# A change to a kernel

A Trainium2 kernel in Tile. Each change is traced through the code before it is run; then its result is given, and at the end why.

## The reference

~~~python
import numpy as np
def setup_inputs():
    return {
        "x": np.random.randn(8192, 8192).astype(np.float32),
        "k": 1,
    }
def reference(x: np.ndarray, k: int) -> np.ndarray:
    return np.rot90(x, k)
import numpy as _np_drawn
_drawn = setup_inputs
def setup_inputs():
    _np_drawn.random.seed(146725708)
    return _drawn()
~~~

## The kernel

This version passes the check below.

~~~python
import copy
import concourse.bass as bass
import concourse.tile as tile
from concourse import mybir
P = 128
R = 1024
T = R // P
W = 4096
G = 4
J = W // (G * P)
CH = G * P
F = G * R
SLOTS = T * J - 1
END = T // 2
H = 2
LAND = 2
OUTS = 3
LINE = 1024
HEAD = 224
def whole_reads(nc):
    for fn in nc.m.functions:
        for block in fn.blocks:
            for n, ins in enumerate(block.instructions):
                if not isinstance(ins, mybir.InstDMACopy):
                    continue
                src = ins.ins[0]
                ap = [list(d) for d in src.ap]
                if len(ap) == 3 and ap[2][0] == 1 and ap[1][0] == ap[2][1]:
                    ap = [ap[0], [1, 1], [1, ap[1][1] * ap[2][1]]]
                    block.instructions[n] = copy.replace(
                        ins,
                        ins=[copy.replace(src, ap=ap)],
                        ant_dge_precooked=False,
                    )
def slot(kk, t, j):
    at = t * J + j if kk % 2 == 0 else J + t + j * T
    return (at + kk // 2 * (J + 1)) % SLOTS
def kernel_body(tc: tile.TileContext, x: bass.AP, k: bass.AP, out: bass.AP):
    nc = tc.nc
    assert k == 1, f"only k=1 supported, got {k}"
    nc.at_finalize(whole_reads)
    N, M = x.shape
    dt = x.dtype
    macros = [(r0, c0) for r0 in range(0, N, R) for c0 in range(0, M, W)]
    KK = len(macros)
    n_out = KK * J
    n_load = KK * T
    assert T == J
    outs = [(kk, range(T), [j]) for kk in range(KK - 1) for j in range(J)]
    wide = T // END
    for t in range(0, T, END):
        for j in range(0, J, wide):
            outs.append((KK - 1, range(t, t + END), range(j, j + wide)))
    assert len(outs) == n_out
    order = [(kk, a, b) for kk in range(KK) for a in range(T) for b in range(J)]
    for i, (kk, t, j) in enumerate(order):
        if i >= SLOTS:
            pk, pj, pt = order[i - SLOTS]
            assert slot(kk, t, j) == slot(pk, pt, pj)
    with tc.tile_critical():
        head = nc.alloc_sbuf_tensor("head", [P, HEAD], dt)
        ident, scratch = head[:, :P], head[:, P : P + 1]
        bufs = [nc.alloc_sbuf_tensor(f"buf{i}", [P, F], dt) for i in range(LAND + OUTS)]
        ring = nc.alloc_sbuf_tensor("ring", [P, SLOTS * CH], dt)
        for b in bufs:
            assert nc.lookup_mloc(b).addr % LINE == 0
        ps = [
            nc.alloc_psum_tensor(f"ps{h}", [P, F // H], mybir.dt.float32)
            for h in range(H)
        ]
        s_id = nc.alloc_semaphore("s_id")
        s_land = [nc.alloc_semaphore(f"s_land{i}") for i in range(LAND + OUTS)]
        s_store = [nc.alloc_semaphore(f"s_store{i}") for i in range(LAND + OUTS)]
        s_rev = nc.alloc_semaphore("s_rev")
        s_first = nc.alloc_semaphore("s_first")
        s_half = nc.alloc_semaphore("s_half")
        s_ev = nc.alloc_semaphore("s_ev")
        def load_buf(m):
            if m < T:
                return m % (LAND + OUTS)
            return LAND + 2 if m == T else (m - T - 1) % LAND
        def out_buf(n):
            e = n - (n_out - J)
            if e < 0:
                return LAND + (n + 1) % OUTS
            ends = [load_buf(n_load - 2)]
            ends += [LAND + (n_out - J + i + 1) % OUTS for i in range(OUTS)]
            ends += [load_buf(n_load - 1)]
            return ends[e % len(ends)]
        pieces, rev = {}, {}
        done = 0
        for m in range(n_load):
            kk, t = divmod(m, T)
            got = []
            if m >= T:
                full = (s_half, H * (m - T + 1))
                first = (s_first, m - T + 2)
            else:
                full = None
                first = (s_first, 1) if t == T - 1 else None
            begin = wide if kk == KK - 1 else 1
            cuts = [0, begin, J - 1, J] if t == T - 1 else [0, J - 1, J]
            if m < T - 1:
                cuts = [0, J]
            for lo, hi in zip(cuts[:-1], cuts[1:]):
                got.append((lo, hi, first if hi == J else full if lo == 0 else None))
                done += 1
                for j in range(lo, hi):
                    rev[m, j] = done
            pieces[m] = got
        def runs(kk, t, lo, hi):
            at = [slot(kk, t, j) for j in range(lo, hi)]
            i = 0
            while i < len(at):
                n = 1
                step = at[i + 1] - at[i] if i + 1 < len(at) else 1
                if step > 0:
                    while i + n < len(at) and at[i + n] - at[i + n - 1] == step:
                        n += 1
                else:
                    step = 1
                yield lo + i, n, at[i], step
                i += n
        def load(e, m):
            r0, c0 = macros[m // T]
            b = load_buf(m)
            e.dma_start(
                out=bufs[b][:], in_=x[r0 + m % T * P : r0 + (m % T + 1) * P, c0 : c0 + W]
            ).then_inc(s_land[b], 16)
        def uses_before(n_or_m, buf):
            return sum(buf(i) == buf(n_or_m) for i in range(n_or_m))
        for m in range(LAND + OUTS):
            load(nc.sync, m)
        with nc.Block() as block:
            @block.gpsimd
            def _(e):
                e.memset(ident, 0.0).then_inc(s_id, 1)
                e.wait_ge(s_id, 1)
                e.affine_select(
                    out=ident,
                    in_=ident,
                    compare_op=mybir.AluOpType.not_equal,
                    fill=1.0,
                    base=0,
                    pattern=[[-1, P]],
                    channel_multiplier=1,
                ).then_inc(s_id, 1)
            @block.sync
            def _(e):
                for m in range(LAND + OUTS, n_load):
                    last = [i for i in range(m) if load_buf(i) == load_buf(m)]
                    e.wait_ge(s_rev, rev[last[-1], J - 1])
                    load(e, m)
                for b in range(LAND + OUTS):
                    n = sum(out_buf(i) == b for i in range(n_out))
                    if n:
                        e.wait_ge(s_store[b], 16 * n)
            @block.vector
            def _(e):
                for m in range(n_load):
                    kk, t = divmod(m, T)
                    b = load_buf(m)
                    a = bufs[b][:].rearrange("p (j c) -> p j c", c=CH)
                    e.wait_ge(s_land[b], 16 * (uses_before(m, load_buf) + 1))
                    for lo, hi, wait in pieces[m]:
                        if wait:
                            e.wait_ge(*wait)
                        for j, n, at, step in runs(kk, t, lo, hi):
                            v = ring[:, at * CH : (at + (n - 1) * step + 1) * CH]
                            i = e.tensor_copy(
                                out=bass.AP(
                                    tensor=v.tensor,
                                    offset=v.offset,
                                    ap=[v.ap[0], [step * CH, n], [1, CH]],
                                ),
                                in_=a[:, j : j + n, ::-1],
                            )
                        i.then_inc(s_rev, 1)
            @block.tensor
            def _(e):
                seen = {}
                def wait(sem, n):
                    if seen.get(sem, 0) < n:
                        seen[sem] = n
                        e.wait_ge(sem, n)
                e.wait_ge(s_id, 2)
                for n, (kk, ts, js) in enumerate(outs):
                    blocks = [(j, g) for j in reversed(js) for g in range(G)]
                    half = len(blocks) // H
                    rows = len(ts) * P
                    def transpose(t, b):
                        j, g = blocks[b]
                        if n:
                            wait(s_ev, H * (n - 1) + b // half + 1)
                        wait(s_rev, rev[kk * T + t, j])
                        at = slot(kk, t, j) * CH + g * P
                        f = b % half * rows + (t - ts[0]) * P
                        i = e.transpose(
                            ps[b // half][:, f : f + P], ring[:, at : at + P], ident
                        )
                        if t == ts[-1] and b % half == half - 1:
                            i.then_inc(s_half, 1)
                        elif t == ts[0] and b == len(blocks) - 1:
                            i.then_inc(s_first, 1)
                    order = [(t, b) for b in range(len(blocks)) for t in ts]
                    if js[0] == 0:
                        order.sort()
                    for t, b in order:
                        transpose(t, b)
            @block.scalar
            def _(e):
                e.wait_ge(s_id, 2)
                e.copy(scratch, ident[:, :1])
                for n, (kk, ts, js) in enumerate(outs):
                    r0, c0 = macros[kk]
                    rows = len(ts) * P
                    b = out_buf(n)
                    for h in range(H):
                        if h == 0:
                            stores = uses_before(n, out_buf)
                            loads = [i for i in range(n_load) if load_buf(i) == b]
                            if stores:
                                e.wait_ge(s_store[b], 16 * stores)
                            elif loads:
                                e.wait_ge(s_rev, rev[loads[-1], J - 1])
                        e.wait_ge(s_half, H * n + h + 1)
                        e.copy(
                            bufs[b][:, h * F // H : (h + 1) * F // H], ps[h][:]
                        ).then_inc(s_ev, 1)
                    top = M - c0 - (js[-1] + 1) * CH
                    e.wait_ge(s_ev, H * (n + 1))
                    e.dma_start(
                        out=out[
                            top : top + len(js) * CH, r0 + ts[0] * P : r0 + ts[0] * P + rows
                        ].rearrange("(g m) f -> m g f", m=P),
                        in_=bufs[b][:].rearrange("m (g f) -> m g f", f=rows),
                    ).then_inc(s_store[b], 16)
_INS = ['x', 'k']
_OUTS = [((8192, 8192), 'float32')]
_NUMBERS = {'k': 1}
def kernel(**inputs):
    import numpy as _np
    import concourse.bacc as _bacc
    import concourse.tile as _tile
    from concourse import mybir as _mybir
    from concourse.bass_utils import run_bass_kernel_spmd as _run
    nc = _bacc.Bacc("TRN2", target_bir_lowering=False, num_devices=1)
    arrays, args = {}, []
    for name in _INS:
        if name in _NUMBERS:
            args.append(_NUMBERS[name])
            continue
        a = _np.ascontiguousarray(inputs[name])
        if a.dtype.kind in "iu":
            a = a.astype(_np.int64)
        arrays[f"in_{name}_dram"] = a
        args.append(nc.dram_tensor(f"in_{name}_dram", a.shape, _mybir.dt.from_np(a.dtype), kind="ExternalInput").ap())
    for i, (shape, dtype) in enumerate(_OUTS):
        dt = _mybir.dt.from_np(_np.dtype(dtype))
        args.append(nc.dram_tensor(f"out_{i}_dram", shape, dt, kind="ExternalOutput").ap())
    with _tile.TileContext(nc) as tc:
        kernel_body(tc, *args)
    r = _run(nc, [arrays], core_ids=[0])
    got = tuple(r.results[0][f"out_{i}_dram"] for i in range(len(_OUTS)))
    return got[0]
~~~

## The check

Each version is built for the chip and then run in the instruction-level simulator with its race detector on. The run must end, and the outputs must be finite and agree with the reference within bounds. A version can fail by a data race, a semaphore race, a deadlock, NaN or inf, wrong values, a read of memory that it has not written, or a refusal by the build. The simulator fills memory that was never written with NaN and refuses most reads of bytes that still belong to an earlier tile. Tile gives a tile its slot at its first write; tiles of one tag take their slots in the order in which the code first writes them, while other ready work may be reordered; a deadlock over slots is found when the kernel is built.

## Change 1, to the kernel above

~~~diff
--- before.py
+++ after.py
@@ -15,6 +15,9 @@
 H = 2
 LAND = 2
 OUTS = 3
+FEW = 28
+SPLIT = 4
+EIGHTH = 32
 LINE = 1024
 HEAD = 224
 def whole_reads(nc):
@@ -52,6 +55,20 @@
         for j in range(0, J, wide):
             outs.append((KK - 1, range(t, t + END), range(j, j + wide)))
     assert len(outs) == n_out
+    kk, ts, js = outs.pop()
+    ends = [js[-1], js[0]]
+    assert len(js) == 2 and END * P * H * G == F
+    few = [(ends[0], i * 2 * FEW, FEW) for i in range(H * G)]
+    rest = [(ends[0], H * G * 2 * FEW, CH - H * G * 2 * FEW)]
+    outs.append((kk, ts, js, [few[:G], few[G:]]))
+    outs.append((kk, ts, js, [[(ends[1], g * P, P) for g in range(G)], rest]))
+    n_out += 1
+    n_few = n_out - 2
+    def halves(n):
+        if len(outs[n]) == 4:
+            return outs[n][3]
+        blocks = [(j, g * P, P) for j in reversed(outs[n][2]) for g in range(G)]
+        return [blocks[: len(blocks) // H], blocks[len(blocks) // H :]]
     order = [(kk, a, b) for kk in range(KK) for a in range(T) for b in range(J)]
     for i, (kk, t, j) in enumerate(order):
         if i >= SLOTS:
@@ -75,16 +92,17 @@
         s_first = nc.alloc_semaphore("s_first")
         s_half = nc.alloc_semaphore("s_half")
         s_ev = nc.alloc_semaphore("s_ev")
+        s_few = nc.alloc_semaphore("s_few")
         def load_buf(m):
             if m < T:
                 return m % (LAND + OUTS)
             return LAND + 2 if m == T else (m - T - 1) % LAND
         def out_buf(n):
-            e = n - (n_out - J)
+            e = n - (KK * J - J)
             if e < 0:
                 return LAND + (n + 1) % OUTS
             ends = [load_buf(n_load - 2)]
-            ends += [LAND + (n_out - J + i + 1) % OUTS for i in range(OUTS)]
+            ends += [LAND + (KK * J - J + i + 1) % OUTS for i in range(OUTS)]
             ends += [load_buf(n_load - 1)]
             return ends[e % len(ends)]
         pieces, rev = {}, {}
@@ -151,8 +169,28 @@
                     last = [i for i in range(m) if load_buf(i) == load_buf(m)]
                     e.wait_ge(s_rev, rev[last[-1], J - 1])
                     load(e, m)
+                kk, ts, js, _ = outs[n_few]
+                b = out_buf(n_few)
+                top = M - macros[kk][1] - (js[-1] + 1) * CH
+                left = macros[kk][0] + ts[0] * P
+                rows = len(ts) * P
+                e.wait_ge(s_ev, H * (n_few + 1))
+                for at in (0, EIGHTH):
+                    for d in range(SPLIT):
+                        first = top + at // EIGHTH * FEW + d
+                        e.dma_start(
+                            out=bass.AP(
+                                tensor=out.tensor,
+                                offset=out[first : first + 1, left : left + 1].offset,
+                                ap=[[SPLIT * M, FEW // SPLIT], [2 * FEW * M, H * G], [1, rows]],
+                            ),
+                            in_=bufs[b][at + d : at + FEW : SPLIT].rearrange(
+                                "m (g f) -> m g f", f=rows
+                            ),
+                        ).then_inc(s_few, 16)
+                e.wait_ge(s_few, 16 * 2 * SPLIT)
                 for b in range(LAND + OUTS):
-                    n = sum(out_buf(i) == b for i in range(n_out))
+                    n = sum(out_buf(i) == b and i != n_few for i in range(n_out))
                     if n:
                         e.wait_ge(s_store[b], 16 * n)
             @block.vector
@@ -184,57 +222,77 @@
                         seen[sem] = n
                         e.wait_ge(sem, n)
                 e.wait_ge(s_id, 2)
-                for n, (kk, ts, js) in enumerate(outs):
-                    blocks = [(j, g) for j in reversed(js) for g in range(G)]
-                    half = len(blocks) // H
+                for n, (kk, ts, js, *_) in enumerate(outs):
+                    parts = halves(n)
                     rows = len(ts) * P
-                    def transpose(t, b):
-                        j, g = blocks[b]
+                    def transpose(t, h, b):
+                        j, off, width = parts[h][b]
                         if n:
-                            wait(s_ev, H * (n - 1) + b // half + 1)
+                            wait(s_ev, H * (n - 1) + h + 1)
                         wait(s_rev, rev[kk * T + t, j])
-                        at = slot(kk, t, j) * CH + g * P
-                        f = b % half * rows + (t - ts[0]) * P
-                        i = e.transpose(
-                            ps[b // half][:, f : f + P], ring[:, at : at + P], ident
-                        )
-                        if t == ts[-1] and b % half == half - 1:
+                        at = slot(kk, t, j) * CH + off
+                        f = b * rows + (t - ts[0]) * P
+                        v = ring[:, at : at + width]
+                        if n == n_few:
+                            v = bass.AP(
+                                tensor=v.tensor,
+                                offset=v.offset,
+                                ap=[v.ap[0], [FEW, 2], [1, EIGHTH]],
+                            )
+                            width = 2 * EIGHTH
+                        i = e.transpose(ps[h][:width, f : f + P], v, ident)
+                        if t == ts[-1] and b == len(parts[h]) - 1:
                             i.then_inc(s_half, 1)
-                        elif t == ts[0] and b == len(blocks) - 1:
+                        elif t == ts[0] and h == H - 1 and b == len(parts[h]) - 1:
                             i.then_inc(s_first, 1)
-                    order = [(t, b) for b in range(len(blocks)) for t in ts]
+                    order = [
+                        (t, h, b) for h in range(H) for b in range(len(parts[h])) for t in ts
+                    ]
                     if js[0] == 0:
                         order.sort()
-                    for t, b in order:
-                        transpose(t, b)
+                    for t, h, b in order:
+                        transpose(t, h, b)
             @block.scalar
             def _(e):
                 e.wait_ge(s_id, 2)
                 e.copy(scratch, ident[:, :1])
-                for n, (kk, ts, js) in enumerate(outs):
+                for n, (kk, ts, js, *_) in enumerate(outs):
                     r0, c0 = macros[kk]
+                    parts = halves(n)
                     rows = len(ts) * P
                     b = out_buf(n)
                     for h in range(H):
                         if h == 0:
-                            stores = uses_before(n, out_buf)
+                            before = uses_before(n, out_buf)
                             loads = [i for i in range(n_load) if load_buf(i) == b]
-                            if stores:
-                                e.wait_ge(s_store[b], 16 * stores)
+                            if before:
+                                e.wait_ge(s_store[b], 16 * before)
                             elif loads:
                                 e.wait_ge(s_rev, rev[loads[-1], J - 1])
                         e.wait_ge(s_half, H * n + h + 1)
+                        width = 2 * EIGHTH if n == n_few else parts[h][0][2]
+                        f = len(parts[h]) * rows
                         e.copy(
-                            bufs[b][:, h * F // H : (h + 1) * F // H], ps[h][:]
+                            bufs[b][:width, h * F // H : h * F // H + f], ps[h][:width, :f]
                         ).then_inc(s_ev, 1)
+                    if n == n_few:
+                        continue
                     top = M - c0 - (js[-1] + 1) * CH
+                    col = r0 + ts[0] * P
                     e.wait_ge(s_ev, H * (n + 1))
-                    e.dma_start(
-                        out=out[
-                            top : top + len(js) * CH, r0 + ts[0] * P : r0 + ts[0] * P + rows
-                        ].rearrange("(g m) f -> m g f", m=P),
-                        in_=bufs[b][:].rearrange("m (g f) -> m g f", f=rows),
-                    ).then_inc(s_store[b], 16)
+                    stores = [(top, 0, F // rows, P)]
+                    if n > n_few:
+                        j, off, width = parts[1][0]
+                        stores = [(top + CH, 0, G, P), (top + off, G, 1, width)]
+                    for first, at, g, width in stores:
+                        e.dma_start(
+                            out=out[first : first + g * width, col : col + rows].rearrange(
+                                "(g m) f -> m g f", m=width
+                            ),
+                            in_=bufs[b][:width, at * rows : (at + g) * rows].rearrange(
+                                "m (g f) -> m g f", f=rows
+                            ),
+                        ).then_inc(s_store[b], 16)
 _INS = ['x', 'k']
 _OUTS = [((8192, 8192), 'float32')]
 _NUMBERS = {'k': 1}
~~~

### Trace

1. The diff, hunk by hunk.
   - Constants `FEW=28`, `SPLIT=4`, `EIGHTH=32`.
   - The last entry of `outs` is split into two, `n_out` grows by one, and `halves(n)` gives the block lists.
   - There is a new semaphore `s_few`. `out_buf` now counts from `KK * J`.
   - Sync issues eight new stores before its final waits, and the final count leaves out `n_few`.
   - Tensor runs over (t, h, b), with a two-piece operand of 64 columns for `n_few`.
   - Scalar copies narrower halves, issues no store at `n_few`, and issues two stores for the last entry.

2. Numbers. KK=16 and T=J=8, so `outs` had 128 entries. The popped entry is (15, 4..7, 6..7), so `ends=[7,6]`. `few` is eight blocks of j=7 at offsets 0, 56, ..., 392; `rest` is (7, 448, 64). Now `n_out=129` and `n_few=127`. Entry 127 holds eight blocks; entry 128 holds four blocks of j=6, then `rest`. Columns 0..447 plus 448..511 of j=7 and all of j=6 are covered once.

3. Does the 64-column operand leave its chunk or read unwritten bytes? Its pattern `[FEW, 2], [1, EIGHTH]` reads off..off+31 and off+28..off+59. At off=392 the last column is 451, inside 512. `wait(s_rev, rev[kk * T + t, j])` covers the whole chunk of j=7. The free dims step inside one partition, and dim 0 is untouched. The output is 64 partitions by 128 columns. The Trainium skill's SBUF page permits later dims as element steps; whether the builder's shape check takes a three-dim operand here cannot be seen, so no fault is claimed.

4. PSUM. For entry 127, f = b*512 + (t-4)*128, at most 1920, so the half's 2048 columns suffice and each write stays in one 512-column bank. Scalar copies `ps[h][:64, :2048]`, all of it written. For entry 128, h=0 is full and h=1 is 64 partitions by 512 columns; the copy has exactly those. Reuse: entry 128 waits for `s_ev` at 255 for h=0 and 256 for h=1, the evacuations of entry 127. PE writes and scalar reads of those banks are therefore ordered.

5. Semaphores of the transposes. With b-major order, `s_half` rises at t=7 on the last block of each half; for entry 128 h=1 that is b=0. `s_first` rises at t=4, h=1, last block. In sorted entries (t, h, b) has the same sequence as the old (t, b). Vector's largest wants are `s_first` 121 and `s_half` 240, from entries up to 120, which are not altered. No cycle arises: sync's new wait comes after all loads have been issued.

6. Buffers. `ends` = [1, 3, 4, 2, 0]: load_buf(126)=1, 121%3=1 gives 3, then 4, then 2, and load_buf(127)=0. Entries 120..128 use 1, 3, 4, 2, 0, 1, 3, 4, 2, so entry 127 has buffer 4 and entry 128 has buffer 2. Buffer 4 had n=1, 4, ..., 118 (40 uses) and 122: `before`=41, and scalar waits for 656. Buffer 2 had n=2, 5, ..., 119 (40) and 123: also 41, wait 656. Both refills are ordered after the old stores.

7. The eight few stores. top = 8192-4096-4096 = 0. For at=0, d=3, partitions 3, 7, ..., 27 (seven) go to rows 3+4m+56g. For at=32, d=3, partitions 35, ..., 59 go to rows 31+4m+56g. Partition p<28 holds column off+p, and partition 32+q holds off+28+q, so the rows match; reversed ring position c of j=7 is output row c. The partition step sits in dim 0. `whole_reads` merges [512, 8] and [1, 512] into 4096 contiguous elements, the same order. Sync first waits for `s_ev` at 256, after both copies of entry 127, and no later copy touches buffer 4. `s_few` receives 8×16=128 and the wait is for 128, so only the full set meets it.

8. The last entry's stores. `stores = [(top + CH, 0, G, P), (top + off, G, 1, width)]`: rows 512..1023 from columns 0..2047 of the buffer, and rows 448..511 from columns 2048..2559 on 64 partitions. h=1 was copied to `h * F // H` = 2048, so the bytes are right and the rows disjoint from step 7. Values appear correct.

9. Does the final count include both of these stores? Both run `.then_inc(s_store[b], 16)` with b=2. The final line is `n = sum(out_buf(i) == b and i != n_few for i in range(n_out))`: for b=2 that is 40 + entry 123 + entry 128 = 42, so the wait is 672. The increments total 41+2 = 43 stores, 688. After 656, which scalar waited for, two stores are in flight at once on one semaphore, and sync wants only 16 of their 32 increments.

10. Can an order on the scalar queue settle which one meets 672? The DMA page of the Trainium skill says that completion is not FIFO per issuing engine, and that two DMAs in flight sharing a semaphore can pass a wait on mixed increments. The first store covers 128 partitions and the second 64, both on sixteen engines, and either or a mixture can reach 672. No wait separates their issue. No other wait covers the rest: buffer 4's count is 41, matching its 41 ordinary stores, and the other buffers have one store per entry.

11. Weighing. Addresses, PSUM reuse, buffer reuse and `s_few` close. The wait for 672 on buffer 2's store semaphore can be met by increments of either last store and leaves one unawaited. Output values would likely still land, so the forecast rests on the race detector seeing that ambiguous wait: a semaphore race. If it orders stores of one queue, that wait would not be ambiguous, though one store would still be left unawaited.

Verdict before the run: it fails with a semaphore race (chance of passing: 27 in 100).

### Result

The version was refused by the build.

~~~text
AssertionError: matmul: the stationary operand (lhsT) lowers to [[32256, 128], [28, 2], [1, 32]], which must be a [K, M] pattern with exactly one free dimension (got 3 dims including the partition dim); slice or rearrange lhsT so its free dims merge (the compiler back end: "RHS AP can only have one free dimension")
  line 320, in kernel: kernel_body(tc, *args)
  line 217, in kernel_body: @block.tensor
  line 254, in _: transpose(t, h, b)
  line 243, in transpose: i = e.transpose(ps[h][:width, f : f + P], v, ident)
~~~

## Trying a fix

The message refuses the stationary operand of `e.transpose`: `[32256, 128]` is the ring's partition step (63 * 512) and count, and `[28, 2], [1, 32]` are the change's `[FEW, 2], [1, EIGHTH]`. With step 28 and a run of 32 they cannot merge, and only one free dimension is allowed. A repair must supply each pair of 28 columns as one run. Columns off to off+55 are already contiguous, so setting `EIGHTH` to 28 puts them on partitions 0 to 55; transpose, copy and stores all follow that constant. Splitting into two transposes would need outputs starting at partition 32. No other transpose has this slip. Separately, step 9's count is mended: buffer 2 receives 43 stores, 688 increments, but sync waits for 672.

~~~diff
--- before.py
+++ after.py
@@ -18,5 +18,5 @@
 FEW = 28
 SPLIT = 4
-EIGHTH = 32
+EIGHTH = 28
 LINE = 1024
 HEAD = 224
@@ -193,5 +193,5 @@
                     n = sum(out_buf(i) == b and i != n_few for i in range(n_out))
                     if n:
-                        e.wait_ge(s_store[b], 16 * n)
+                        e.wait_ge(s_store[b], 16 * (n + (b == out_buf(n_out - 1))))
             @block.vector
             def _(e):
@@ -233,12 +233,7 @@
                         at = slot(kk, t, j) * CH + off
                         f = b * rows + (t - ts[0]) * P
+                        if n == n_few:
+                            width = 2 * EIGHTH
                         v = ring[:, at : at + width]
-                        if n == n_few:
-                            v = bass.AP(
-                                tensor=v.tensor,
-                                offset=v.offset,
-                                ap=[v.ap[0], [FEW, 2], [1, EIGHTH]],
-                            )
-                            width = 2 * EIGHTH
                         i = e.transpose(ps[h][:width, f : f + P], v, ident)
                         if t == ts[-1] and b == len(parts[h]) - 1:
~~~

The operand becomes 128 partitions by 56 contiguous columns, with one free dimension. Stores read partitions 0 to 27 and 28 to 55, seven per store, and their rows remain 56g + p. The copy reads 56 written partitions. Sync's wait on buffer 2 becomes 688, the full total, so the two last stores share the semaphore without a partial wait. The remaining risk is a builder or detector objection to the stepped partition slices or the narrow stores, which the first refusal may have hidden. Chance of passing: 83 in 100.

The patched version passed the check.

The pass confirms that a 56-column slice is accepted and that all rows come out right; the patched version was not run on a chip. The patch cures the fault. It gives up the second group's start at partition 32, now 28. One run per pair is not the only possible repair, as the try had it: two plain 32-column transposes, one written from partition 32, would also give each operand one free dimension, but that was not tried. Raising the wait to 688 was not tested alone, so the run proves no race in 672.

## Why change 1 failed

The Trainium skill's tensor page makes the data of a transpose the stationary operand: `out = in.T @ identity` beside `lhsT.T @ rhs`. The deciding rule, one free dimension for that operand, comes from the build's message. Before the change every transpose read `ring[:, at : at + P]`, a plain slice, so the rule was always kept.

The store count rests on another rule: with both last stores in flight on one semaphore, only the full total says that both have landed.

On a chip. The build refuses this version, so no program exists and nothing reaches a chip.

The trace in hindsight. Step 3 went wrong. It wrote out the operand's pattern, then closed with "whether the builder's shape check takes a three-dim operand here cannot be seen, so no fault is claimed". It leaned on the SBUF page's general statement that later dims are element steps, which does not settle how many a stationary operand may have. This operand was the first transpose data with two free dims, which deserved the top rank as a possible refusal.

Steps 9 and 10 named a second fault, and their count holds: 43 stores against a wait for 42. The increments of the two last stores are ordered neither after that wait nor after one another. No run shows it failing, since the build refused the version before any semaphore was exercised and the patched version mends both places at once. Step 11 therefore forecast a failure but named the wrong kind. The recounts of banks and buffers in steps 4 and 6 hold.

To carry over. When a change hands a transpose a hand-built pattern as its data, treat it as a matmul's stationary operand and check that its free dims merge into one: the outer step must equal the inner step times the inner count.
